# A change to a kernel

A Trainium2 kernel in Tile. Each change is traced through the code before it is run; then its result is given, and at the end why.

## The inputs

From the reference program:

~~~python
D_MODEL = 1024
BATCH = 1
SEQ = 512
DEPTH = 2
GLA_HEADS = 4
GLA_DK = 64
GLA_DV = 128
GLA_RANK = 16
GLA_TAU = 16.0
GLA_CHUNK = 64
DIFF_HEADS = 4
DIFF_DH = 64
DIFF_DV = 2 * DIFF_DH
Q_BLOCK = 128
REL_BUCKETS = 32
REL_MAX_DIST = 128
N_GROUPS = 4
EXPERTS_PER_GROUP = 8
N_EXPERTS = N_GROUPS * EXPERTS_PER_GROUP
TOP_K = 2
D_EXPERT = D_MODEL // 2
RMS_EPS = 1e-6
GLA_QK_W = GLA_HEADS * GLA_DK
GLA_V_W = GLA_HEADS * GLA_DV
DIFF_QK_W = DIFF_HEADS * 2 * DIFF_DH
DIFF_V_W = DIFF_HEADS * DIFF_DV
IN_SPLITS = (GLA_QK_W, GLA_QK_W, GLA_V_W, GLA_V_W, GLA_RANK, GLA_RANK,
             DIFF_QK_W, DIFF_QK_W, DIFF_V_W, D_MODEL, D_MODEL)
D_IN = GLA_QK_W * 2 + GLA_V_W * 2 + GLA_RANK * 2 + DIFF_QK_W * 2 + DIFF_V_W + D_MODEL * 2
kernel_name = 'hybrid_gla_diffattn_hmoe_encoder'
_drawn_inputs = setup_inputs
def setup_inputs(seed: int = 0) -> dict:
    key = jax.random.key(seed)
    ks = jax.random.split(key, 26)
    nrm = lambda k, shape, s: jax.random.normal(k, shape, jnp.float32) * s
    gain = lambda k, shape: 1.0 + 0.05 * jax.random.normal(k, shape, jnp.float32)
    D = D_MODEL
    return {
        'x': nrm(ks[0], (BATCH, SEQ, D), 1.0),
        'c': nrm(ks[1], (BATCH, D), 1.0),
        'w_ada': nrm(ks[2], (DEPTH, D, 6 * D), 0.5 * D ** -0.5),
        'b_ada': nrm(ks[3], (DEPTH, 6 * D), 0.01),
        'norm1_g': gain(ks[4], (DEPTH, D)),
        'norm2_g': gain(ks[5], (DEPTH, D)),
        'w_in': nrm(ks[6], (DEPTH, D, D_IN), D ** -0.5),
        'gla_w_up': nrm(ks[7], (DEPTH, 2, GLA_RANK, GLA_QK_W), GLA_RANK ** -0.5),
        'gla_b_up': nrm(ks[8], (DEPTH, 2, GLA_QK_W), 0.1),
        'gla_norm_g': gain(ks[9], (DEPTH, GLA_DV)),
        'diff_qnorm_g': gain(ks[10], (DEPTH, DIFF_DH)),
        'diff_knorm_g': gain(ks[11], (DEPTH, DIFF_DH)),
        'diff_lambda': nrm(ks[12], (DEPTH, 4, DIFF_DH), 0.1),
        'diff_subnorm_g': gain(ks[13], (DEPTH, DIFF_DV)),
        'rel_bias': nrm(ks[14], (REL_BUCKETS, DIFF_HEADS), 0.5),
        'w_branch_a': nrm(ks[15], (DEPTH, GLA_V_W, D), GLA_V_W ** -0.5),
        'w_branch_b': nrm(ks[16], (DEPTH, DIFF_V_W, D), DIFF_V_W ** -0.5),
        'w_out': nrm(ks[17], (DEPTH, D, D), D ** -0.5),
        'w_router_group': nrm(ks[18], (DEPTH, D, N_GROUPS), D ** -0.5),
        'b_router_group': nrm(ks[19], (DEPTH, N_GROUPS), 0.01),
        'w_router_expert': nrm(ks[20], (DEPTH, D, N_EXPERTS), D ** -0.5),
        'b_router_expert': nrm(ks[21], (DEPTH, N_EXPERTS), 0.01),
        'w_expert_in': nrm(ks[22], (DEPTH, N_EXPERTS, D, 2 * D_EXPERT), D ** -0.5),
        'w_expert_out': nrm(ks[23], (DEPTH, N_EXPERTS, D_EXPERT, D), D_EXPERT ** -0.5),
    }
def setup_inputs(seed=0):
    import zlib
    import numpy as np
    out = dict(_drawn_inputs(seed))
    spreads = {}
    factors = {'b_ada': 3.212,
     'gla_b_up': 5.709,
     'gla_norm_g': 4.387,
     'diff_qnorm_g': 8.0,
     'diff_knorm_g': 8.0,
     'diff_lambda': 5.984,
     'diff_subnorm_g': 4.096,
     'rel_bias': 2.711,
     'b_router_group': 8.0,
     'b_router_expert': 6.913}
    for name, (base, spread) in spreads.items():
        noise = np.random.default_rng([zlib.crc32(name.encode()), seed]).standard_normal(out[name].shape)
        drawn = base * np.exp(spread * noise) if base else spread * noise
        out[name] = __import__('jax').numpy.asarray(drawn.astype(out[name].dtype))
    for name, factor in factors.items():
        out[name] = (out[name] * factor).astype(out[name].dtype)
    return out
~~~

## The kernel

This version passes the check below. Parts that the changes do not touch are left out, as marked.

~~~python
import math
from contextlib import ExitStack
import concourse.bass as bass
import concourse.tile as tile
from concourse import mybir
from concourse.bass import ds
F32 = mybir.dt.float32
F32R = mybir.dt.float32r
BF16 = mybir.dt.bfloat16
I32 = mybir.dt.int32
U8 = mybir.dt.uint8
AF = mybir.ActivationFunctionType
ALU = mybir.AluOpType
AX = mybir.AxisListType
PSUM = bass.MemoryType.PSUM
DRAM = bass.MemoryType.DRAM
P = 128
D = 1024
S = 512
NT = S // P
KT = D // P
H = 4
NE = 32
CAP = 64
NSP = 16
NFIX = 4
GROUPS = [[[(0, 64), (1, 64)], [(2, 64), (3, 64)]],
          [[(6, 64), (7, 64)], [(8, 64), (9, 64)]],
          [[(10, 64), (11, 64)], [(22, 32), (23, 32), (24, 32), (25, 32)]],
          [[(4, 96), (26, 32)], [(5, 96), (27, 32)]],
          [[(12, 64), (13, 64)], [(14, 64), (15, 64)]],
          [[(16, 64), (17, 64)], [(18, 64), (19, 64)]],
          [[(28, 32), (29, 32), (30, 32), (31, 32)], [(20, 64), (21, 64)]]]
WIDE, MEDIUM, SMALL = 4, 6, 22
PLACES = [r for g in GROUPS for p in g for r, _ in p]
FIRST = [sum(len(p) for g in GROUPS[:i] for p in g) for i in range(len(GROUPS))]
MOST = max(sum(len(p) for p in g) for g in GROUPS)
EPS = 1e-6
BUCKETS = [(-511, 15), (-90, 14), (-63, 13), (-45, 12), (-31, 11), (-22, 10), (-15, 9), (-11, 8),
           (-7, 7), (-6, 6), (-5, 5), (-4, 4), (-3, 3), (-2, 2), (-1, 1), (0, 0),
           (1, 17), (2, 18), (3, 19), (4, 20), (5, 21), (6, 22), (7, 23), (8, 24),
           (12, 25), (16, 26), (23, 27), (32, 28), (46, 29), (64, 30), (91, 31), (512, None)]
SPAN = 1024
def build(tc, x_in, c_in, w_ada, b_ada, norm1_g, norm2_g, w_in, gla_w_up, gla_b_up, gla_norm_g,
          diff_qnorm_g, diff_knorm_g, diff_lambda, diff_subnorm_g, rel_bias,
          w_branch_a, w_branch_b, w_out, w_rg, b_rg, w_re, b_re, w1, w2, out, depth=2, dbg=None):
    nc = tc.nc
    top = ExitStack()
    def pool(name, side=None, space=None, bufs=1):
        kw = dict(name=name, bufs=bufs, reuse_waits="tile")
        if side:
            kw["side"] = side
        if space is not None:
            kw["space"] = space
        return tc.tile_pool(**kw)
    cp = top.enter_context(pool("cp"))
    pp = top.enter_context(pool("pp"))
    wp = top.enter_context(pool("wp"))
# ... lines 59 to 65 stand in the diff
        return ps_s.tile([P, 512], F32, tag="s", name=name, bufs=4)
    def const(shape, dt, name):
        return cp.tile(shape, dt, name=name, tag=name)
    ident = const([P, P], F32, "ident")
    nc.gpsimd.memset(ident, 0.0)
    nc.gpsimd.affine_select(ident, ident, pattern=[[-1, P]], compare_op=ALU.not_equal, fill=1.0,
                            base=0, channel_multiplier=1)
    ones = const([P, P], F32, "ones")
    nc.gpsimd.memset(ones, 1.0)
    tri = const([P, 4, P], F32, "tri")
    nc.gpsimd.memset(tri, 1.0 / 16.0)
    def block_diag(t):
        nc.gpsimd.affine_select(t[:, 0:64], t[:, 0:64], pattern=[[0, 64]], compare_op=ALU.is_gt, fill=0.0,
                                base=64, channel_multiplier=-1)
        nc.gpsimd.affine_select(t[:, 64:128], t[:, 64:128], pattern=[[0, 64]], compare_op=ALU.is_ge, fill=0.0,
                                base=-64, channel_multiplier=1)
    for k, (step, chan, op) in enumerate([(1, -1, ALU.is_ge), (-1, 1, ALU.is_ge),
                                          (-1, 1, ALU.is_gt), (1, -1, ALU.is_gt)]):
        nc.gpsimd.affine_select(tri[:, k, :], tri[:, k, :], pattern=[[step, P]], compare_op=op, fill=0.0,
                                base=0, channel_multiplier=chan)
        block_diag(tri[:, k, :])
    chunk_of = const([P, 2], F32, "chunk_of")
    nc.gpsimd.memset(chunk_of, 1.0 / 16.0)
    nc.gpsimd.affine_select(chunk_of[:, 0:1], chunk_of[:, 0:1], pattern=[[0, 1]], compare_op=ALU.is_gt, fill=0.0,
                            base=64, channel_multiplier=-1)
    nc.gpsimd.affine_select(chunk_of[:, 1:2], chunk_of[:, 1:2], pattern=[[0, 1]], compare_op=ALU.is_ge, fill=0.0,
                            base=-64, channel_multiplier=1)
    mask_f = const([P, P], U8, "mask_f")
    mask_b = const([P, P], U8, "mask_b")
    nc.vector.tensor_scalar(mask_f, tri[:, 0, :], 0.0, None, op0=ALU.is_gt)
    nc.vector.tensor_scalar(mask_b, tri[:, 2, :], 0.0, None, op0=ALU.is_gt)
    before = const([P, P], BF16, "before")
    ones_h = const([P, P], BF16, "ones_h")
    nc.gpsimd.memset(ones_h, 1.0)
    nc.gpsimd.memset(before, 1.0)
    nc.gpsimd.affine_select(before, before, pattern=[[1, P]], compare_op=ALU.is_gt, fill=0.0,
                            base=0, channel_multiplier=-1)
    ip_cm = pool("ip")
    ip = ip_cm.__enter__()
    def iota(shape, name, pattern, base=0, chan=0):
        ti = ip.tile([P, 512], I32, tag="iota_i", name=f"{name}_i", bufs=2)
        n = 1
        for v in shape:
            n *= v
        nc.gpsimd.iota(ti[:, :n], pattern=pattern, base=base, channel_multiplier=chan)
        t = const([P, n], F32, name)
        nc.vector.tensor_copy(t, ti[:, :n])
        return t
    slot_no = iota([97], "slot_no", [[1, 97]])
    tok_id = iota([NT], "tok_id", [[-P, NT]], base=S, chan=-1)
    down8 = iota([8], "down8", [[-1, 8]], base=8)
    exp_no = slot_no[:, 0:NE]
    slot_1 = slot_no[:, 1:97]
    caps = iota([8], "caps", [[CAP, 8]], base=CAP)
# ... lines 120 to 123 left out
    place = const([P, NE], F32, "place")
    i0 = 0
    while i0 < NE:
# ... lines 127 to 129 left out
        nc.vector.tensor_copy(place[:, i0:i1], exp_no[:, PLACES[i0]:PLACES[i0] + i1 - i0])
# ... lines 131 to 134 left out
    def bias_table(bp):
# ... lines 136 to 139 left out
        for half in range(2):
            F = wp.tile([P, H, 512], F32, tag="w", name=f"F{half}", bufs=NW)
            o = 512 * half - 511
            for (lo, b), (hi, _) in zip(BUCKETS[:-1], BUCKETS[1:]):
# ... lines 144 to 157 left out
    rows = ap0.tile([P, P], F32, name="rows")
    nc.sync.dma_start(rows[0:8, :], c_in.rearrange("o (k p) -> (o k) p", p=P))
    nc.sync.dma_start(rows[8:24, :], norm1_g.rearrange("l (k p) -> (l k) p", p=P))
    for l_ in range(2):
        nc.sync.dma_start(rows[24 + 32 * l_:56 + 32 * l_, :], b_ada[l_:l_ + 1, 0:4 * D].rearrange("o (k p) -> (o k) p", p=P))
    x = xp.tile([P, NT, D], F32, name="x0", tag="x")
# ... lines 164 to 167 left out
    nc.tensor.transpose(p_[:, 0:88], rows[0:88, :], ident[0:88, 0:88])
# ... lines 169 to 179 left out
    def load_w(src, name):
        t = wp.tile([P, 2048], F32, tag="w", name=name, bufs=NW)
        v = t.rearrange("p (k c) -> p k c", k=src.shape[1])
        nc.sync.dma_start(v, src)
        return v
    def ada_cols(l, j, tp, name):
        t = pp.tile([P, KT], F32, tag=name, name=name, bufs=1)
        v = tp.tile([P, D], F32, tag="bias", name=f"{name}_r", bufs=2)[0:KT, 0:P]
# ... lines 188 to 192 left out
    rows_d = dr.tile([6, 1, D], F32, name="rows_d")
    def ada_ahead(l, j, ap, slot):
        acc = ap.tile([P, D], F32, tag="acc", name=f"acc{l}_{j}", bufs=2)
        for q in range(4):
            w = slot(f"wada{l}_{j}{q}").rearrange("p a n -> p (a n)").rearrange("p (k n) -> p k n", k=2)
            nc.sync.dma_start(w, w_ada[l, q * 256:(q + 1) * 256, j * D:(j + 1) * D].rearrange("(k p) n -> p k n", p=P))
# ... lines 199 to 214 left out
    def ada_row(l, j, name, rp, tp):
        t = rp.tile([P, D], F32, tag=name, name=f"{name}{l}", bufs=1)
        nc.sync.dma_start(t, rows_d[j].broadcast_to([P, D]))
        b = tp.tile([P, D], F32, tag="bias", name=f"b_{name}{l}", bufs=2)
        nc.sync.dma_start(b, b_ada[l:l + 1, j * D:(j + 1) * D].broadcast_to([P, D]))
        nc.vector.tensor_tensor(t, t, b, op=ALU.add)
        return t
# ... lines 222 to 248 left out
    def low_part(lo, src, hi, spare=None):
        flip[0] += 1
        if flip[0] % 4 == 0 if spare is None else spare:
            nc.gpsimd.tensor_tensor(lo, src, hi.bitcast(F32), op=ALU.subtract)
        else:
            nc.vector.tensor_tensor(lo, src, hi.bitcast(F32), op=ALU.subtract)
# ... lines 255 to 258 left out
    def project(src, act, name, sp, natural, evac, ready=(), spare=0):
        nk = src.shape[0] // P
        banks = [mm_bank(f"{name}_b{j}") for j in range(4)]
        for q in range(nk // 4):
            w = ready[q] if q < len(ready) else load_w(src[q * 512:(q + 1) * 512].rearrange("(k p) n -> p k n", p=P), f"{name}_w{q}")
# ... lines 264 to 278 left out
    xs = dr.tile([NT, P, D], F32, name="xs")
# ... lines 280 to 284 left out
    def load_quarter(q):
        w = ap0.tile([P, KT, 2, 256], F32, tag="w0", name=f"wada0_q{q}", bufs=4)
        for a in range(2):
            for i, j in enumerate((1, 0)):
                c0 = j * D + q * 256
# ... lines 290 to 292 left out
    xn = [wp.tile([P, 2, D], F32, tag="w", name=f"xn{t}", bufs=NW) for t in range(2)]
    for t in range(NT):
        nc.scalar.activation(xn[t // 2][:, t % 2, :], x[:, t, :], AF.Square, accum_out=ss0[:, t:t + 1])
    for q in range(4):
        load_quarter(q)
        if q % 2 == 0:
            w = wp.tile([P, 4, 512], F32, tag="w", name=f"qk0_w{q}", bufs=NW)
# ... lines 300 to 323 left out
    for l in range(depth):
        lam_init = 0.8 - 0.6 * math.exp(-0.3 * l)
        def four_h(dt, nm):
            t_ = pp.tile([P, 4, 512], dt, tag="h", name=nm, bufs=KT // 2)
# ... lines 328 to 340 left out
        with pool(f"n1_{l}") as n1:
            def across(k):
                p = s_bank(f"xT{l}_{k}")
                for t in range(NT):
                    src = xn[t // 2][:, t % 2, :] if l == 0 else x[:, t, :]
                    ins = nc.tensor.transpose(p[:, t * P:(t + 1) * P], src[:, k * P:(k + 1) * P], ident)
                    if l == 0:
                        pin(ins)
                return p
            if l == 0:
                ss = ss0
                rstd_of(ss, D, n1)
# ... lines 353 to 355 left out
            else:
# ... lines 357 to 363 left out
                rstd_of(ss, D, n1)
                xg_ = [None] * KT
                for k in range(KT):
                    xg_[k] = n1.tile([P, S], F32, tag="xg", name=f"xg{l}_{k}", bufs=KT)
# ... lines 368 to 472 left out
        def slot_d(nm):
            tag = ("dk", "dv", "dq")[turn_d[0] % 3] if turn_d[0] < 12 else ("dk", "dv")[turn_d[0] % 2]
            turn_d[0] += 1
            return dqp.tile([P, NT, 512], F32, tag=tag, name=nm, bufs=1)
# ... lines 477 to 499 left out
        sg = g.tile([P, NT, 512], F32, name="sg")
# ... lines 501 to 525 left out
        mna = [g.tile([P, 2, 512], F32, tag=nm, name=f"mna{l}_{nm}", bufs=1) for nm in ("st", "so")]
# ... lines 527 to 540 left out
        def evac_gg(j, bank):
            th = g.tile([P, 512], F32, tag="on", name=f"th{l}_{j}", bufs=2)
            nc.scalar.activation(th, bank, AF.Tanh, scale=0.5)
            nc.vector.scalar_tensor_tensor(sg[:, j, :], th, 1.0, bank, op0=ALU.add, op1=ALU.mult)
            v = sg[:, j, :].rearrange("p (h d) -> p h d", h=H)
# ... lines 546 to 554 left out
            sq = wpool.tile([P, NT, P], F32, tag="on", name=f"{name}_sq", bufs=nb)
# ... lines 556 to 560 left out
            on = wpool.tile([P, NT, P], F32, tag="on", name=f"{name}_on", bufs=nb)
# ... lines 562 to 569 left out
        def gla_decays(h):
            n_ = f"g{l}_{h}"
            T = lambda nm, b=2, w=512: g.tile([P, NT, w // NT], F32, tag=nm, name=f"{n_}_{nm}", bufs=b)
# ... lines 573 to 637 left out
        def gla_out(h, qdT, aT, st, so):
# ... lines 639 to 643 left out
            for t in range(NT):
                ts_ = slice(t * P, (t + 1) * P)
                nc.tensor.matmul(po[:, ts_], aT[:, t, :], gv[:, t, hs], start=True, stop=False)
                for s_ in range(2):
                    c0 = t * P + 64 * s_
                    nc.tensor.matmul(po[64 * s_:64 * s_ + 64, ts_], qdT[:, c0:c0 + 64], so[:, 2 * t + s_, :],
                                     start=False, stop=True)
            out_norm(po, sg[:, :, hs], f"{n_}_n", g, oaT, h, 2)
# ... lines 652 to 711 left out
        for h in range(H):
# ... lines 713 to 718 left out
            for c_ in range(2):
                cs = slice(h * P + 64 * c_, h * P + 64 * c_ + 64)
                for src, nm in ((dq, "q"), (dk, "k")):
                    pt = s_bank(f"{n_}_t{nm}{c_}")
                    nd = a.tile([P, NT, 2, 64], F32, tag="on", name=f"{n_}_{nm}n{c_}", bufs=5)
                    nc.vector.tensor_tensor(
                        nd, src[:, :, cs].rearrange("p t (o d) -> p t o d", o=1).broadcast_to([P, NT, 2, 64]),
                        ss8[:, 0 if nm == "q" else 1, :, 2 * h + c_].rearrange(
# ... lines 727 to 729 left out
                    hi_ = a.tile([P, S], F32R, tag=nm + "h", name=f"{n_}_{nm}h{c_}", bufs=2)
                    if nm == "q":
# ... lines 732 to 741 left out
            for qt in range(NT):
# ... lines 743 to 762 left out
                pw = s_bank(f"{m_}_w")
                for k in range(NT):
                    nc.tensor.transpose(pw[:, k * P:(k + 1) * P], es[0][:, k * P:(k + 1) * P], ident)
                wT = a.tile([P, S], F32, tag="on", name=f"{m_}_wT", bufs=5)
# ... lines 767 to 777 left out
                    nc.scalar.activation(dst[4 * n + j], bank, AF.Tanh, scale=0.5)
                project(w_in[l, :, c0 + 512 * n:c0 + 512 * (n + 1)], hact, f"{name}{l}_{n}", d1, False, evac)
        ta, tb, mh, ml = [None] * KT, [None] * KT, [None] * KT, [None] * KT
        gate(3104, ta, slot_b, "ga")
        for n in range(2):
            def evac(j, bank, n=n):
                v = ta[4 * n + j]
                nc.vector.scalar_tensor_tensor(v, v, 1.0, bank, op0=ALU.add, op1=ALU.mult)
            project(w_branch_a[l, :, 512 * n:512 * (n + 1)], lambda k: (oaT[0][k], oaT[1][k]),
                    f"ya{l}_{n}", d1, False, evac)
        a_cm.__exit__(None, None, None)
        dq_cm.__exit__(None, None, None)
        xp_cm = pool(f"xp{l}", side="right")
        xp = xp_cm.__enter__()
        x = xp.tile([P, NT, D], F32, name=f"x{l + 1}", tag="x")
        rw_cm = pool(f"rw_{l}", side="right")
        rw = rw_cm.__enter__()
        wa_cm = pool(f"wa_{l}", side="right")
        wa = wa_cm.__enter__()
        e_cm = pool(f"e_{l}")
        e_ = e_cm.__enter__()
        e2_cm = pool(f"e2_{l}")
        e2 = e2_cm.__enter__()
        gate(4128, tb, slot_a, "gb")
        g1b = ada_row(l, 2, "g1b", e_, e2)
        for t in range(NT):
            nc.sync.dma_start(x[:, t, :], x_src[t])
        half_b = {}
        for n in range(2):
            def evac(j, bank, n=n):
                k = 4 * n + j
                nc.vector.scalar_tensor_tensor(tb[k], tb[k], 1.0, bank, op0=ALU.add, op1=ALU.mult)
                half_b[n] = nc.vector.tensor_tensor(ta[k], ta[k], tb[k], op=ALU.add)
                mh[k] = slot_a(F32R, f"mh{l}_{k}")
                ml[k] = (slot_a if k == 0 else slot_b)(F32R, f"ml{l}_{k}")
                nc.scalar.activation(mh[k], ta[k], AF.Copy)
                low_part(ml[k], ta[k], mh[k])
            project(w_branch_b[l, :, 512 * n:512 * (n + 1)], lambda k: (obT[0][k], obT[1][k]),
                    f"yb{l}_{n}", d1, False, evac)
        wr = rw.tile([P, KT, 36], F32, name="wr")
        nc.gpsimd.dma_start(wr[:, :, 0:4], w_rg[l].rearrange("(k p) n -> p k n", p=P))
        nc.gpsimd.dma_start(wr[:, :, 4:36], w_re[l].rearrange("(k p) n -> p k n", p=P))
        br = rw.tile([P, 36], F32, name="br")
        nc.gpsimd.dma_start(br[:, 0:4], b_rg[l:l + 1, :].broadcast_to([P, 4]))
        nc.gpsimd.dma_start(br[:, 4:36], b_re[l:l + 1, :].broadcast_to([P, 32]))
        sh2 = ada_row(l, 3, "sh2", rw, e2)
        sh2c = ada_cols(l, 3, e2, f"sh2_{l}0")
        brs = rw.tile([P, 36], F32, name="brs")
        shT = e_.tile([P, KT, 36], F32, tag="tm", name=f"shT{l}", bufs=2)
        p = s_bank(f"brs{l}_p")
        nc.vector.tensor_tensor(shT, wr, sh2c.rearrange("p (k o) -> p k o", o=1).broadcast_to([P, KT, 36]), op=ALU.mult)
# ... lines 829 to 835 stand in the diff
            nc.vector.scalar_tensor_tensor(G2, G2, 1.0, n2, op0=ALU.add, op1=ALU.mult)
            g2b = ada_row(l, 5, "g2b", rw, e2)
            if l + 1 < depth:
                gain[l + 1] = ada_cols(l + 1, 1, e2, f"gain{l + 1}")
                nc.vector.scalar_tensor_tensor(gain[l + 1], gain[l + 1], 1.0, g1r[:, l + 1, :], op0=ALU.add, op1=ALU.mult)
                shift[l + 1] = ada_cols(l + 1, 0, e2, f"shift{l + 1}")
        e2_cm.__exit__(None, None, None)
        ea_cm = pool(f"ea_{l}", side="right")
        ea = ea_cm.__enter__()
        R = ea.tile([P, NT, NE], F32, name="R")
        G = ea.tile([P, NT, NE], F32, name="G")
        turn_D = [0]
        def slot_D(dt, shape, name):
            turn_D[0] += 1
            return (ea if turn_D[0] % 2 else mp).tile(shape, dt, tag="Dt", name=name, bufs=1)
        def evac_x(n):
            def evac(j, bank):
                ns = slice(512 * n, 512 * (n + 1))
                tm = e_.tile([P, 512], F32, tag="tm", name=f"tm{l}_{n}{j}", bufs=2)
                nc.vector.scalar_tensor_tensor(tm, bank, 0.5, g1b[:, ns], op0=ALU.mult, op1=ALU.mult)
                nc.vector.tensor_tensor(x[:, j, ns], x[:, j, ns], tm, op=ALU.add)
            return evac
        project(w_out[l, :, 0:512], lambda k: (mh[k], ml[k]), f"wo{l}_0", d1, True, evac_x(0))
        lgt = rw.tile([P, NT, 36], F32, name=f"lgt{l}", tag="lgt")
        ss = rw.tile([P, NT], F32, name=f"ss2_{l}", tag="ss2")
        hT, xG = {}, {}
        for n in range(2):
            for t, v in enumerate(four_h(F32, f"hT{l}_{n}")):
                hT[t, n] = v
        for t in (0, 2):
            for i, v in enumerate(four_h(F32, f"xG{l}_{t}")):
                xG[t + i // 2, i % 2] = v
        lg0 = rw.tile([P, NT, 36], F32, name=f"lg0_{l}", tag="lg0")
        ssh = rw.tile([P, 2, NT], F32, name=f"ssh_{l}", tag="ssh")
        def scaled(t, n):
            ns = slice(512 * n, 512 * (n + 1))
            nc.scalar.activation(hT[t, n], x[:, t, ns], AF.Square, accum_out=ssh[:, n, t:t + 1])
            nc.vector.tensor_tensor(xG[t, n], x[:, t, ns], G2[:, ns], op=ALU.mult)
        def turned(t, n):
            pt = s_bank(f"hT{l}_{t}{n}p")
            for k in range(4):
                ins = nc.tensor.transpose(pt[:, k * P:(k + 1) * P], xG[t, n][:, k * P:(k + 1) * P], ident)
                if n:
                    tc.keep_in_program_order(ins)
            nc.scalar.activation(hT[t, n], pt, AF.Copy)
        def route(pr, t, n):
            for k in range(4):
                ins = nc.tensor.matmul(pr, hT[t, n][:, k * P:(k + 1) * P], wr[:, 4 * n + k, :], start=(k == 0), stop=(k == 3))
                if n:
                    tc.keep_in_program_order(ins)
        def root(t):
            nc.vector.tensor_tensor(ss[:, t:t + 1], ssh[:, 0, t:t + 1], ssh[:, 1, t:t + 1], op=ALU.add)
            rstd_of(ss[:, t:t + 1], D, rw)
# ... lines 889 to 908 left out
        def assign(a, b, make, before_it):
            nt = b - a
            vt = lambda nm, n, dt=F32: make(nt * n, nm, dt).rearrange("p (t n) -> p t n", t=nt)
            def first_max(dst, val, top, n, tmp, nm):
                tt(tmp, val, bc3(top, n), op=ALU.is_equal)
                tt(tmp, tmp, row3(down8[:, 8 - n:8], nt, n), op=ALU.mult)
                mx_ = make(nt, nm)
# ... lines 916 to 922 left out
            es_, ev = in_groups(vt(f"es_{a}", 32)), vt(f"ev{a}", 8)
            tt(es_, in_groups(lgt[:, a:b, 4:36]), both(ohg, ev)[0], op=ALU.mult)
            rsum(ev, es_.rearrange("p t g e -> p t e g"))
            m1, m2 = make(nt, f"m1{a}"), make(nt, f"m2{a}")
            oh1, oh2, e2_, t8 = vt(f"oh1{a}", 8), vt(f"oh2{a}", 8), vt(f"e2{a}", 8), vt(f"t8{a}", 8)
# ... lines 928 to 936 left out
            return dict(all=Mh, Mh=before_it + [Mh[:, t, :] for t in range(nt)], gl=gl, gm=gm, ohg=ohg, ev=ev, m1=m1, m2=m2, oh1=oh1,
                        oh2=oh2, t8=t8, t4=t4, mk=mk, e2=e2_, make=make, a=a)
# ... lines 939 to 949 left out
        def gates(d, G_):
# ... lines 951 to 972 left out
            gk = d["e2"]
# ... lines 974 to 977 left out
        def one_hot(D_, R_, widths):
            e0 = c0 = 0
            while e0 < len(widths):
                w, e1 = widths[e0], e0 + 1
                while e1 < len(widths) and widths[e1] == w:
                    e1 += 1
                n = e1 - e0
                ins = nc.vector.tensor_tensor(
# ... lines 986 to 989 left out
            return ins
        def gather_into(bank, k, D_, W, ts):
            for t in ts:
                for kk in range(2):
# ... lines 994 to 996 left out
                    ins = nc.tensor.matmul(o_, xG[t, n_][:, cs], D_[t].bitcast(F32), start=(t == 0 and kk == 0),
                                           stop=(t == NT - 1 and kk == 1))
                    if t < 2:
                        tc.keep_in_program_order(ins)
# ... lines 1001 to 1030 left out
        else:
# ... lines 1032 to 1058 left out
            early = assign(0, 2, lambda n, nm, dt=F32: ea.tile([P, n], dt, name=nm), [])
            D0 = slot_D(F32R, [P, NT, 256], f"D{l}_0")
# ... lines 1061 to 1106 left out
        mp = mp_cm.__enter__()
        tok_i = mp.tile([P, S], I32, tag="Sm", name=f"tok_i{l}", bufs=2)
        nc.gpsimd.iota(tok_i, pattern=[[-1, S]], base=S, channel_multiplier=0)
        nc.gpsimd.tensor_copy(tok_no, tok_i)
        late = assign(2, 4, lambda n, nm, dt=F32: r.tile([P, n], dt, name=nm), early["Mh"])
# ... lines 1112 to 1118 left out
        def select(oh, n, name):
            picked = []
            for src, nm in ((R, "R"), (G, "G")):
                d = mp.tile([P, MOST, NT], F32, tag="c" + nm, name=f"{name}_c{nm}", bufs=2)[:, 0:n]
                for a in range(0, n, 4):
                    m_ = min(4, n - a)
                    t2 = mp.tile([P, 4, NT, NE], F32, tag="t2", name=f"{name}_t2{nm}{a}", bufs=1)[:, 0:m_]
                    nc.vector.tensor_tensor(t2, src.rearrange("p (o t) e -> p o t e", o=1).broadcast_to([P, m_, NT, NE]),
                                            oh[:, a:a + m_].rearrange("p n (o e) -> p n o e", o=1).broadcast_to([P, m_, NT, NE]), op=ALU.mult)
                    nc.vector.tensor_reduce(d[:, a:a + m_], t2, axis=AX.X, op=ALU.add)
                picked.append(d.rearrange("p n t -> p t n"))
            return picked
        def order():
            cnt, key, rk = (r.tile([P, NE], F32, name=nm) for nm in ("cnt", "key", "rk"))
            nc.vector.tensor_copy(cnt, pk_[:, 2 * NE:3 * NE])
            nc.vector.scalar_tensor_tensor(key, cnt, float(NE), tie, op0=ALU.mult, op1=ALU.add)
            sq_ = mp.tile([P, NE, NE], F32, tag="Dt", name=f"sq_{l}", bufs=1)
# ... lines 1136 to 1139 left out
            tt(oh_p, across(rk, NE), along(place, NE), op=ALU.is_equal)
# ... lines 1141 to 1146 left out
            for first in (MEDIUM, SMALL):
                nc.vector.tensor_scalar(un, rk, float(first), 32.0, op0=ALU.is_ge, op1=ALU.mult)
                tt(ext, ext, un, op=ALU.subtract)
            tt(cnt, cnt, ext, op=ALU.subtract)
            u3 = mp.tile([P, NE, 8], F32, tag="Sm", name=f"u3_{l}", bufs=2)
# ... lines 1152 to 1170 left out
            nc.vector.tensor_scalar(base, base, 1.0, float(CAP), op0=ALU.add, op1=ALU.mult)
            tt(oh_u, ue(exp_no), uj(uf), op=ALU.is_equal)
            uq = mp.tile([P, NSP, NE], F32, tag="Sm", name=f"uq_{l}", bufs=2)
# ... lines 1174 to 1183 left out
            nc.vector.tensor_copy(npair, nf)
        def holds(Gc, n, name):
            tgs = mp.tile([P, NT, 2 + 2 * MOST], F32R, tag="tgs", name=f"{name}_tgs", bufs=2)
            nc.vector.tensor_copy(tgs[:, :, 0], tok_id)
            nc.vector.tensor_copy(tgs[:, :, 1], tok_id)
            nc.vector.tensor_copy(tgs[:, :, 2:2 + n], Gc)
            nc.vector.tensor_tensor(tgs[:, :, 2 + n:2 + 2 * n], Gc, tgs[:, :, 2:2 + n].bitcast(F32), op=ALU.subtract)
            return tgs
        def hots(Rc, widths, name, ts, Dt=None):
            if Dt is None:
                Dt = slot_D(F32R, [P, NT, 256], f"{name}_D")
            for t in ts:
                ins = one_hot(Dt[:, t, 0:sum(widths)], Rc[:, t, :], widths)
            return Dt, ins
        def gather(W, name):
            xg = mp.tile([P, KT, 256], F32, tag="xg", name=f"{name}_x", bufs=2)
            def step(k):
                gather_into(gbank[k], k, [D0[:, t, 0:W] for t in range(NT)], W, range(2, NT))
                nc.scalar.activation(xg[:, k:k + 2, 0:W], gbank[k][:, 0:2 * W].rearrange("p (k s) -> p k s", k=2), AF.Copy)
            return xg, [lambda k=k: step(k) for k in range(0, KT, 2)]
        def marks(Dt, tgs, n, s_, first, hs, name):
            d0 = P * s_
            pi = s_bank(f"{name}_i")
            for t in range(NT):
                queued(nc.tensor.matmul, pi[:, 0:2 + 2 * n], Dt[:, t, d0:d0 + P], tgs[:, t, 0:2 + 2 * n], start=(t == 0), stop=(t == NT - 1))
            tg = mp.tile([P, 2], F32, tag="tok", name=f"{name}_tok", bufs=6)
            tok, gt = tg[:, 0:1], tg[:, 1:2]
            nc.vector.tensor_copy(tok, pi[:, 0:1])
            for i, h_ in enumerate(hs):
                g0 = 2 + first + i
                nc.vector.tensor_reduce(gt[h_], pi[h_, g0:g0 + n + 1:n], axis=AX.X, op=ALU.add)
            return tok, gt
        def fetch(toks, name):
            rows_ = mp.tile([P, 2, 2, 512], F32, tag="rows", name=f"{name}_r", bufs=1)
            nc.gpsimd.memset(rows_[:, 0:len(toks)], 0.0)
            for s_, tok in enumerate(toks):
                idx = mp.tile([P, 1], I32, tag="idx", name=f"{name}{s_}_idx", bufs=2)
                nc.vector.tensor_scalar(idx, tok, -1.0, float(S), op0=ALU.mult, op1=ALU.add)
                for n_ in range(2):
                    nc.gpsimd.indirect_dma_start(out=rows_[:, s_, n_, :], out_offset=None, in_=hrow[l][n_],
                                                 in_offset=bass.IndirectOffsetOnAxis(ap=idx, axis=0),
                                                 bounds_check=S - 1, oob_is_err=False)
            return rows_
        def bring(got, name):
            toks, rows_ = got
            xg = mp.tile([P, KT, 256], F32, tag="xg", name=f"{name}_x", bufs=2)
            for s_ in range(len(toks)):
                for n_ in range(2):
                    pt = s_bank(f"{name}_xT{s_}{n_}")
                    for k in range(4):
                        queued(nc.tensor.transpose, pt[:, k * P:(k + 1) * P], rows_[:, s_, n_, k * P:(k + 1) * P], ident)
# ... lines 1235 to 1244 stand in the diff
            pl, tag, nb = first_tags[n] if n < len(first_tags) else tags[(n - len(first_tags)) % len(tags)]
            return pl.tile([P, 2, D], F32, tag=tag, name=name, bufs=nb)
        def part(wd, e, rs, cs, t_):
            v = t_.rearrange("p a d -> p (a d)").rearrange("p (k n) -> p k n", n=cs.stop - cs.start)
            if isinstance(e, int):
# ... lines 1250 to 1256 stand in the diff
            def rows(k, n):
                q = k // 2
                if q not in held:
                    held[q] = part(wd, e, slice(q * 256, (q + 1) * 256), slice(0, D), place_for(f"{name}{q}"))
                return held[q][:, k % 2, 512 * n:512 * (n + 1)]
            return rows
        def by_columns(wd, e, name):
            held = {}
            def rows(k, n):
                if n not in held:
                    held[n] = part(wd, e, slice(0, 512), slice(512 * n, 512 * (n + 1)), place_for(f"{name}{n}"))
                return held[n][:, k, :]
            return rows
        def one_by_one(wd, e, buf):
            def rows(k, n):
                if n == 0:
                    nc.sync.dma_start(buf, wd[l][ds(e, 1), k * P:(k + 1) * P, :].rearrange("e p n -> p (e n)"))
                return buf[:, 512 * n:512 * (n + 1)]
            return rows
        queue = [None]
        def queued(op, *a, **kw):
            if queue[0] is None:
                queue[0] = op(*a, **kw)
            else:
                with tc.issue_after(queue[0].ins):
# ... lines 1282 to 1289 stand in the diff
                for w in widths:
                    self.hs.append(slice(c0, c0 + w))
                    c0 += w
                self.parts = [(i, slice(a, a + 32)) for i, h_ in enumerate(self.hs) for a in range(h_.start, h_.stop, 32)]
            def hidden(self, lo=0, hi=KT, between={}):
                xg, d0, name = self.xg, P * self.s_, self.name
                if lo == 0:
                    if steps:
                        steps.pop(0)()
                        steps.pop(0)()
                    self.pgu = [mm_bank(f"{name}_gu{n_}") for n_ in range(2)]
                pgu = self.pgu
                for k in range(lo, hi):
                    if steps and k and k % 2 == 0:
                        steps.pop(0)()
                    ws = [[w(k, n_) for w in self.w1s] for n_ in range(2)]
                    for n_ in range(2):
                        for i, h_ in self.parts:
                            queued(nc.tensor.matmul, pgu[n_][h_, :], xg[:, k, d0 + h_.start:d0 + h_.stop],
                                   ws[n_][i], start=(k == 0), stop=(k == KT - 1))
                    if k in between:
                        between[k]()
                if hi < KT:
                    return
                self.mark()
# ... lines 1315 to 1321 stand in the diff
                if self.marks is None:
                    self.marks = marks(D0, tgs0, 4, self.s_, self.first, self.hs, self.name)
            def turn(self):
# ... lines 1325 to 1331 stand in the diff
                py = [mm_bank(f"{name}_y{n}") for n in range(2)]
                ni = range(len(self.parts))
                if self.split:
                    order_ = [(n, k, i) for n in range(2) for k in range(4) for i in ni]
                else:
                    order_ = [(n, k, i) for k in range(4) for n in range(2) for i in ni]
                for n, k, i in order_:
                    e, h_ = self.parts[i]
                    queued(nc.tensor.matmul, py[n][h_, :], self.hT[:, k * P + h_.start:k * P + h_.stop],
                           self.w2s[e](k, n), start=(k == 0), stop=(k == 3))
                for n in range(2):
                    self.parted(py, n)
            def parted(self, py, n):
                ym = sh2
                if n == 0:
                    y = mp.tile([P, 2, D], F32R, tag="y", name=f"{self.name}_y", bufs=2)
                    self.yh, self.yl = y[:, 0, :], y[:, 1, :]
                ns = slice(512 * n, 512 * (n + 1))
                nc.vector.tensor_tensor(ym[:, ns], py[n], g2b[:, ns], op=ALU.mult)
                nc.scalar.activation(self.yh[:, ns], ym[:, ns], AF.Copy)
                if self.split:
                    nc.vector.tensor_tensor(self.yl[:, ns], ym[:, ns], self.yh[:, ns].bitcast(F32), op=ALU.subtract)
                else:
                    low_part(self.yl[:, ns], ym[:, ns], self.yh[:, ns])
            def add(self, t, n):
                ns = slice(512 * n, 512 * (n + 1))
                pc_ = s_bank(f"{self.name}_c{t}{n}")
                queued(nc.tensor.matmul, pc_, self.Sm[:, t * P:(t + 1) * P], self.yh[:, ns], start=True, stop=False)
                queued(nc.tensor.matmul, pc_, self.Sm[:, t * P:(t + 1) * P], self.yl[:, ns], start=False, stop=True)
                nc.vector.tensor_tensor(x[:, t, ns], x[:, t, ns], pc_, op=ALU.add)
            def combine(self, lo=0, hi=2 * NT):
                for j in range(lo, hi):
                    self.add(j // 2, j % 2)
        def start(gi):
            p_, nm = FIRST[gi], f"m{l}_{gi}"
            widths = [w for p in GROUPS[gi] for _, w in p]
            n = len(widths)
            Rc, Gc = select(oh_p[:, p_:p_ + n, :], n, nm)
            return hots(Rc, widths, nm, range(NT))[0], holds(Gc, n, nm), n
        def find(Dt, tgs, n, us_, name):
            for u_ in us_:
                u_.marks = marks(Dt, tgs, n, u_.s_, u_.first, u_.hs, u_.name)
            toks = [u_.marks[0] for u_ in us_]
            return toks, fetch(toks, name)
        def passes(gi):
            us_, p_, first = [], FIRST[gi], 0
            for s_, places in enumerate(GROUPS[gi]):
                ws = [w for _, w in places]
                final = gi == len(GROUPS) - 1 and s_ == 1
                es_ = [p if gi == 0 else nc.sync.value_load(eid[0:1, p:p + 1], min_val=0, max_val=NE - 1)
                       for p in range(p_ + first, p_ + first + len(ws))]
                nm = f"m{l}_{gi}{s_}"
                us_.append(Slots([ahead(w1, e, f"{nm}_w1{i}") for i, e in enumerate(es_)],
                                 [(by_columns if final else ahead)(w2, e, f"{nm}_w2{i}") for i, e in enumerate(es_)],
                                 ws, first, s_, nm, final))
                first += len(ws)
            return us_
        def rest():
            queue[0] = None
            n_more = nc.values_load(npair[0:1, 0:1], min_val=0, max_val=8)
            with tc.If(n_more > 0):
                with tc.For_i(0, n_more, 1) as it:
                    nm = f"m{l}_d"
                    es_ = [nc.sync.value_load(uid[0:1, ds(it * 2 + i, 1)], min_val=0, max_val=NE - 1) for i in range(2)]
# ... lines 1396 to 1404 stand in the diff
                    u.result()
                    u.combine()
            queue[0] = None
        _, ins = hots(R[:, :, 0:4], [64] * 4, f"m{l}_0", range(2, NT), D0)
        with tc.issue_after(ins.ins):
            gates(early, G[:, 0:2])
            gates(late, G[:, 2:4])
            order()
        tgs0 = holds(G[:, :, 0:4], 4, f"m{l}_0")
        xg, steps = gather(256, f"m{l}_0")
        us = passes(0)
        for u in us:
            u.xg = xg
        last = nxt = got = None
        for gi in range(len(GROUPS)):
            now = us
            for s_, u in enumerate(now):
# ... lines 1422 to 1428 stand in the diff
                        for w in u.w2s:
                            w(k, 0)
                    us[1].hidden(0, 2)
                elif u.split:
                    u.hidden(0, 4)
                    last.combine()
                    u.hidden(4)
                    u.turn()
                    last = None
                else:
                    def between():
                        nonlocal got
                        u.mark()
                        if ask:
                            got = find(*nxt, later, f"m{l}_{gi + 1}")
                        last.combine(0, 3)
                    u.hidden(2 if gi == 0 else 0, between={4: between})
                    last.combine(3, 6)
                if not u.split:
                    u.turn()
                if last:
                    last.combine(6)
                if s_ == len(now) - 1 and gi + 1 < len(GROUPS):
                    us = later
                    xg = bring(got, f"m{l}_{gi + 1}")
                    for v in us:
                        v.xg = xg
                    if gi == len(GROUPS) - 2:
                        for w, k in [(w, k) for k in (0, 2) for w in u.w2s] + [(w, 0) for w in us[0].w1s]:
                            w(k, 0)
                        rest()
                u.result()
                last = u
        for n in range(2):
            ns = slice(512 * n, 512 * (n + 1))
            for t in range(NT):
                last.add(t, n)
                dst = xs[t] if l + 1 < depth else out[0, t * P:(t + 1) * P, :]
                nc.sync.dma_start(dst[:, ns], x[:, t, ns])
        mp_cm.__exit__(None, None, None)
        r_cm.__exit__(None, None, None)
        m_cm.__exit__(None, None, None)
        wb_cm.__exit__(None, None, None)
        ea_cm.__exit__(None, None, None)
        wa_cm.__exit__(None, None, None)
        rw_cm.__exit__(None, None, None)
        x_src = xs
    if dbg == "mix":
        for t in range(NT):
            nc.sync.dma_start(out[0, t * P:(t + 1) * P, :], x[:, t, :])
    xp_cm.__exit__(None, None, None)
    top.close()
# ... lines 1481 to 1502 left out
~~~

## The check

Each version is built for the chip and then run in the instruction-level simulator with its race detector on. The run must end, and the outputs must be finite and agree with the reference within bounds. A version can fail by a data race, a semaphore race, a deadlock, NaN or inf, wrong values, a read of memory that it has not written, or a refusal by the build. The simulator fills memory that was never written with NaN and refuses most reads of bytes that still belong to an earlier tile. Tile gives a tile its slot at its first write; tiles of one tag take their slots in the order in which the code first writes them, while other ready work may be reordered; a deadlock over slots is found when the kernel is built. The race detector takes semaphore waits and drains, with what follows from them, as order. Queue order serves between TensorE's matmuls and transposes, except in the row-tile case below; on another engine it does not order a compute instruction's write after an earlier compute instruction's read, whatever the distance. It also counts as data races, when nothing orders them, two engines on one PSUM bank and 32-partition quadrant, reads included; two matmuls from different row tiles of one tiling mode into one bank and quadrant; and two Pool instructions in which different Q7 cores both read or both write the same 16 partitions, the cores being counted from each operand's start partition. A wait on an engine's compute instruction covers its earlier compute instructions. Most reads of SBUF or PSUM bytes last written under another tensor's name are refused, padding included.

## Change 1, to the kernel above

~~~diff
--- before.py
+++ after.py
@@ -59,7 +59,7 @@
     ps_m = top.enter_context(pool("ps_m", space=PSUM))
     ps_s = top.enter_context(pool("ps_s", space=PSUM))
     dr = top.enter_context(pool("dr", space=DRAM))
-    NW, NWA, NWB = 4, 3, 1
+    NW, NWA, NWB = 4, 3, 2
     def mm_bank(name):
         return ps_m.tile([P, 512], F32, tag="mm", name=name, bufs=4)
     def s_bank(name):
@@ -829,7 +829,7 @@
         nc.vector.tensor_reduce(brs, shT.rearrange("p k n -> p n k"), axis=AX.X, op=ALU.add)
         nc.tensor.matmul(p[:, 0:36], ones, brs, start=True, stop=True)
         nc.vector.tensor_tensor(brs, p[:, 0:36], br, op=ALU.add)
-        G2 = ada_row(l, 4, "G2", rw, e2)
+        G2 = ada_row(l, 4, "G2", e_, e2)
         n2 = e2.tile([P, D], F32, tag="bias", name=f"n2_{l}", bufs=2)
         nc.sync.dma_start(n2, norm2_g[l:l + 1, :].broadcast_to([P, D]))
         with tc.issue_after(half_b[0].ins):
@@ -1235,10 +1235,10 @@
                     nc.scalar.activation(xg[:, 4 * n_:4 * n_ + 4, s_ * P:(s_ + 1) * P],
                                          pt.rearrange("p (k s) -> p k s", k=4), AF.Copy)
             return xg
-        turn = [0]
+        turn, last_load = [0], [None]
         t_a, t_b, t_w, t_h = [(wa, "wa", NWA)], [(wb, "wb", NWB)], [(wp, "w", NW)], [(pp, "h", KT // 2)]
         tags = t_a * NWA + t_b * NWB + t_w * NW + t_h * (KT // 2)
-        first_tags = t_a * NWA + t_w * NW + t_h + t_b * NWB + [(mp, "xg", 2), (mp, "y", 2), (mp, "y", 2)] + t_h * (KT // 2 - 1)
+        first_tags = t_a * NWA + t_w * NW + t_h + t_b * NWB + [(mp, "xg", 2), (mp, "rows", 1), (mp, "y", 2), (mp, "y", 2)] + t_h * (KT // 2 - 1)
         def place_for(name):
             n = turn[0]
             turn[0] += 1
@@ -1250,7 +1250,7 @@
                 src = wd[l, e, rs, cs].rearrange("(k p) n -> p k n", p=P)
             else:
                 src = wd[l][ds(e, 1), rs, cs].rearrange("e (k p) n -> p (e k) n", p=P)
-            nc.sync.dma_start(v, src)
+            last_load[0] = nc.sync.dma_start(v, src)
             return v
         def ahead(wd, e, name):
             held = {}
@@ -1282,8 +1282,8 @@
                     queue[0] = op(*a, **kw)
             return queue[0]
         class Slots:
-            def __init__(self, w1s, w2s, widths, first, s_, name, split=False):
-                self.split, self.marks = split, None
+            def __init__(self, w1s, w2s, widths, first, s_, name, split=False, place="hTe"):
+                self.split, self.marks, self.place = split, None, place
                 self.w1s, self.w2s, self.s_, self.name = w1s, w2s, s_, name
                 self.first = first
                 self.hs, c0 = [], 0
@@ -1315,7 +1315,7 @@
                 tok, gt = self.marks
                 self.Sm = mp.tile([P, S], F32R, tag="Sm", name=f"{name}_S", bufs=2)
                 nc.vector.tensor_scalar(self.Sm, tok_no, tok, None, op0=ALU.is_equal)
-                self.h = mp.tile([P, 512], F32, tag="sg", name=f"{name}_sg", bufs=2)
+                self.h = mp.tile([P, 512], F32, tag="sg", name=f"{name}_sg", bufs=1)
                 nc.scalar.activation(self.h, pgu[0], AF.Silu)
                 nc.vector.scalar_tensor_tensor(self.h, self.h, gt, pgu[1], op0=ALU.mult, op1=ALU.mult)
             def mark(self):
@@ -1325,7 +1325,7 @@
                 ph = s_bank(f"{self.name}_hT")
                 for k in range(4):
                     queued(nc.tensor.transpose, ph[:, k * P:(k + 1) * P], self.h[:, k * P:(k + 1) * P], ident)
-                self.hT = mp.tile([P, 512], F32, tag="hTe", name=f"{self.name}_hTe", bufs=2)
+                self.hT = mp.tile([P, 512], F32, tag=self.place, name=f"{self.name}_hTe", bufs=1)
                 nc.scalar.activation(self.hT, ph, AF.Copy)
             def result(self):
                 name = self.name
@@ -1396,9 +1396,10 @@
                     Rc, Gc = select(oh_u[:, ds(it * 2, 2), :], 2, nm)
                     for i in range(2):
                         nc.vector.tensor_scalar(Rc[:, :, i], Rc[:, :, i], base[:, ds(it * 2 + i, 1)], None, op0=ALU.subtract)
-                    bufs = (G2, mp.tile([P, 2, D], F32, tag="y", name=f"{nm}_w", bufs=2)[:, 0, :])
+                    both_w = mp.tile([P, 2, D], F32, tag="y", name=f"{nm}_w", bufs=2)
+                    bufs = (both_w[:, 0, :], both_w[:, 1, :])
                     u = Slots([one_by_one(w1, e, b) for e, b in zip(es_, bufs)],
-                              [one_by_one(w2, e, b) for e, b in zip(es_, bufs)], [CAP, CAP], 0, 0, nm)
+                              [one_by_one(w2, e, b) for e, b in zip(es_, bufs)], [CAP, CAP], 0, 0, nm, place="t2")
                     u.xg = bring(find(hots(Rc, [CAP, CAP], nm, range(NT))[0], holds(Gc, 2, nm), 2, [u], nm), nm)
                     u.hidden()
                     u.turn()
@@ -1422,7 +1423,13 @@
                 ask = gi + 1 < len(GROUPS) and s_ == (1 if gi == 0 else 0)
                 if ask:
                     nxt = start(gi + 1)
-                    later = passes(gi + 1)
+                    if gi == 0:
+                        for w, k in [(w, k) for k in (2, 4, 6) for w in u.w1s] + [(w, k) for k in (0, 2) for w in u.w2s]:
+                            w(k, 0)
+                        with tc.issue_after(last_load[0].ins):
+                            later = passes(gi + 1)
+                    else:
+                        later = passes(gi + 1)
                 if gi == 0 and s_ == 0:
                     u.hidden()
                     for k in (0, 2):
~~~

### Trace

1. Inventory, in diff order.
- `NWB` 1→2: the `wb` tag gains one [P,2,D] F32 slot, 8 KiB per partition.
- `G2` moves from pool `rw` to `e_`, 4 KiB.
- `last_load` is added. `first_tags` gains `(mp, "rows", 1)` and also has a second `wb`. `tags` grows from 12 to 13 entries.
- `part` records its DMA in `last_load[0]`.
- `Slots` takes `place`. `sg` and `hTe` go from 2 bufs to 1, 2 KiB less each.
- `rest()`: both weight buffers become halves of one `y` tile, and `G2` is no longer a buffer. Its `hT` goes to tag `t2`.
- Group 0, second unit: the remaining weight loads are traced early, and the group 1 value loads are issued after the last of them.

2. Space. In the expert phase `wb` adds 8192 B. `rw` loses 4096 B, and `sg` and `hTe` lose 2048 B each, so the net is 0. While `e_` and `rw` both live, moving `G2` between them leaves the sum as it was. Where `wb` is opened relative to the close of `e_` is left out, so a peak there cannot be formed.

3. Lifetime of `G2`. Its readers are the two `scalar_tensor_tensor` operands and `scaled`: `nc.vector.tensor_tensor(xG[t, n], x[:, t, ns], G2[:, ns]...)`. Its late reader and writer was `rest()`, and the diff removes that one. Could `e_` be closed before `scaled` runs? `scaled(t, 1)` needs `x` after `evac_x(1)`, which itself uses `g1b` and `tm` from `e_`. The call sites and the exit are left out, so nothing printed shows a read after the close.

4. Slot numbers. `first_tags` is now wa 0-2, w 3-6, h 7, wb 8-9, xg 10, rows 11, y 12-13, h 14-16. The cycle after that, from 17, is wa×3, wb×2, w×4, h×4.
Group 0 unit 0 `hidden()` loads two experts × 4 quarters, indices 0-7. The `for k in (0, 2)` loop loads w2 into 8, 9 (wb), 10 (xg) and 11 (rows). `us[1].hidden(0, 2)` loads 12 and 13 (y).
Shapes: `rows` is [P,2,2,512] = 8192 B, and a weight tile [P,2,D] is also 8192 B. The weight DMA covers all 2048 elements.

5. Does the `y` use deadlock? Unit 0's `result()` writes a `y` tile, and both slots hold unit 1's quarter 0. `held[0]` serves only k=0 and 1 (`q = k // 2`). Those matmuls are traced in `us[1].hidden(0, 2)`, ahead of unit 0's `turn()` and `result()`, and `queued` keeps PE in that order. Both slots are therefore released without needing unit 0's result.

6. Does `rows` with bufs=1 deadlock? Index 11 is w2 quarter 1 of expert 1, last read by the matmuls of unit 0's `result()`. The next `rows` writer is `nc.gpsimd.memset(rows_...)` in `fetch`, which `find` calls, itself called from `between` at k=4 of unit 1. That is traced after unit 0's result, which does not depend on it, so the release comes without the memset, and an early memset only waits for the slot. The later `rows` tile is read by `bring`. The memset covers both `s_` entries for two tokens, so no stale weight bytes are read.

7. `xg`: group 0's gather writes one slot in the `steps` (two at the start, one each at k=2 and k=4). Index 10 takes the other and is released in unit 0's result. Group 1's `bring` comes after unit 1's `turn()`, so at least one slot is free.

8. The early loads. Unit 1 w1 at k=2,4,6 gives 14-19, and w2 gives 20-23.
- 14-16 take `h`. Their older users are `hT`/`xG`, whose last gather reads fall in the steps of unit 0's hidden.
- 17-19 take `wa`, previously 0-2, read in unit 0's hidden.
- 20-21 take `wb`, previously 8-9, read in unit 0's result.
- 22-23 take `w`, previously 3-4.
Every release is traced earlier. Then `us[1].hidden(2...)` finds everything in `held`.

9. `issue_after(last_load[0].ins)`: the last load is index 23 on sync, and `passes(1)` traces sync `value_load`s. The edge runs from those to the load. Does any load 14-23 depend on `eid` or on group 1 work? For `gi == 0` the expert is the integer `p`, so no cycle forms. `ask` is true only at `s_ == 1` for gi 0, after the loop has made loads, so `last_load[0]` is not None.

10. A middle trip: group 1 unit 0 takes 24-31 = w, w, h×4, wa, wa. Their former holders were w1 tiles of group 0, all consumed by unit 1's hidden. w2 takes 32 (wa), 33-34 (wb) and 35 (w). The `wb` holders 20-21 were read in unit 1's `result()`, already traced.

11. At gi=5 eight tiles are traced before `u.result()`: four w2 of unit 1 and four w1 of the last group. With 13 slots in rotation they displace tiles loaded 13 earlier. Unit 1's w2 is among the new ones, and its eight w1 tiles are already consumed by its finished hidden. No slot is wanted while an untraced read holds it.

12. `sg` with one slot: `self.h` is written at the end of `hidden` and read by the transposes in `turn`. Unit 1's `hidden(0, 2)` returns at `if hi < KT`. In the split case `hidden(4)` follows unit 0's turn. Rest runs after unit 1's `turn()`, so its `h` finds the slot released.

13. `hTe` with one slot: in the ordinary flow `result()` of one unit precedes `turn()` of the next. Rest is the exception, since it runs between `u.turn()` and `u.result()` and one slot would be stuck. The line `[CAP, CAP], 0, 0, nm, place="t2"` sends rest's `hT` elsewhere. `t2` is [P,4,4,32] = 512 F32, the same 2048 B with bufs=1. Its `select` users end in `tensor_reduce`, ahead of the turn. `hT` is read in the same iteration's `result()`, and the next `select` comes later. The activation writes all 512 columns.

14. Rest's `y`: before rest, `last.combine(6)` ends the previous unit's `y`, and `u` has not made its own. `both_w` takes one slot, the result's `y` the other. At the loop's end both are free for `u.result()`. The halves are disjoint, and `one_by_one` writes a row block of 1024 columns before the matmuls read it. Refills are ordered by the tile dependencies. DMA into SBUF and TensorE reads of it are legal.

15. Engines and banks: no PSUM tile or tile position changes. `both_w` does not shadow `both`. Values and summation order are unchanged, so there is no numeric drift.

16. Weighing. No printed line gives a cycle, stale read or unordered access. The riskiest new use is the single `hTe` slot around `rest()`, closed by `place="t2"`; next is `rows`, closed by unit 0's result preceding `find`. What remains is the unseen close of `e_` against `wb` and `scaled`. The forecast is that the version should pass.

Verdict before the run: it passes the check (chance of passing: 81 in 100).

### Result

The version passed the check. It also gave the right result on a Trainium2 chip.

## Why change 1 passed

A near version deadlocked:

~~~text
DeadlockException: Deadlock detected!
Tile m0_d_hTe_7624 (needed by I-7448, BassTileConditionalBlock from kernel.py::1392) is waiting for a slot of tag 'hTe' of pool 'mp_0' (bufs=1); all of that tag's slots are held by m0_51_hTe_7383.
If the tiles on a line above must be live at the same time, raise bufs= for their tag or give some of them another tag.
  line 1506, in kernel: with tile.TileContext(nc) as tc:
~~~

From that version to this one:

~~~diff
--- before.py
+++ after.py
@@ -1283,6 +1283,6 @@
             return queue[0]
         class Slots:
-            def __init__(self, w1s, w2s, widths, first, s_, name, split=False):
-                self.split, self.marks = split, None
+            def __init__(self, w1s, w2s, widths, first, s_, name, split=False, place="hTe"):
+                self.split, self.marks, self.place = split, None, place
                 self.w1s, self.w2s, self.s_, self.name = w1s, w2s, s_, name
                 self.first = first
@@ -1326,5 +1326,5 @@
                 for k in range(4):
                     queued(nc.tensor.transpose, ph[:, k * P:(k + 1) * P], self.h[:, k * P:(k + 1) * P], ident)
-                self.hT = mp.tile([P, 512], F32, tag="hTe", name=f"{self.name}_hTe", bufs=1)
+                self.hT = mp.tile([P, 512], F32, tag=self.place, name=f"{self.name}_hTe", bufs=1)
                 nc.scalar.activation(self.hT, ph, AF.Copy)
             def result(self):
@@ -1400,5 +1400,5 @@
                     bufs = (both_w[:, 0, :], both_w[:, 1, :])
                     u = Slots([one_by_one(w1, e, b) for e, b in zip(es_, bufs)],
-                              [one_by_one(w2, e, b) for e, b in zip(es_, bufs)], [CAP, CAP], 0, 0, nm)
+                              [one_by_one(w2, e, b) for e, b in zip(es_, bufs)], [CAP, CAP], 0, 0, nm, place="t2")
                     u.xg = bring(find(hots(Rc, [CAP, CAP], nm, range(NT))[0], holds(Gc, 2, nm), 2, [u], nm), nm)
                     u.hidden()
~~~

The risky place is the single `hTe` slot around `rest()`. At `gi == len(GROUPS) - 2` the order in the code is `u.turn()`, `rest()`, `u.result()`. `turn` writes `self.hT`, and `result` reads it in its matmuls, which here stay behind the block because their `mm` banks are first written after the block's, so the unit's tile stays live across the whole block that `rest()` traces. With `bufs=1`, a second tile of that tag inside the block can never get a slot.

The near version shows this. Its message says `m0_d_hTe_7624`, needed by the conditional block I-7448, waits while `m0_51_hTe_7383` holds all slots. The name `m0_51` is layer 0, group 5, unit 1. The lines that differ give the inner unit `place="t2"` and make `turn` use `tag=self.place`.

In `t2` the slot is free in time. `select` fills `t2` tiles and ends each with `tensor_reduce` before `turn`. The inner `hT` is read in the same iteration's `result()`, before the next `select`. Both shapes hold 512 F32 per partition, and the activation writes all 512 columns. The deciding rule, from the message and the code: a tile live across a block must not hold the only slot of a tag first written inside it.

The trace in hindsight. The forecast was right. Step 13 decided it: it found that "one slot would be stuck" and closed that with `place="t2"`, as the near version's message confirms.

One detail in step 3 is false: "Its readers are the two `scalar_tensor_tensor` operands". In `scalar_tensor_tensor(G2, G2, 1.0, n2, ...)` the first `G2` is the output, so that instruction reads it once. The list also omits the add in `ada_row`, `nc.vector.tensor_tensor(t, t, b, op=ALU.add)`, which reads `G2` as `t`. The verdict does not rest on this.

Steps 2 and 3 rested on left-out lines for the close of `e_`. The pass settles that the build found space and that the simulator met no stale read there. The recounted slot indices, including 14-23 and 24-35, stand.

To carry over. When a tag is cut to one slot, look for a nested block traced between a tile's write and its last read, and check that the block writes no tile of that tag. If its tile is moved to another tag, check that this tag's earlier tiles are finished and that its next ones come after the moved tile's last read.
